# A change to a kernel

A Trainium2 kernel in Tile. Each change is traced through the code before it is run; then its result is given, and at the end why.

## The inputs

From the reference program:

~~~python
D_MODEL = 1024
BATCH = 1
SEQ = 512
DEPTH = 1
D_HEAD = 64
NSA_HEADS = 8
NSA_KV_HEADS = 2
NSA_GROUP = NSA_HEADS // NSA_KV_HEADS
D_NSA = NSA_HEADS * D_HEAD
D_KV = NSA_KV_HEADS * D_HEAD
N_BRANCH = 3
N_GATES = NSA_HEADS * N_BRANCH
CMP_BLOCK = 32
CMP_STRIDE = 16
CMP_HIDDEN = 256
SEL_BLOCK = 64
SEL_TOPK = 16
WINDOW = 512
Q_BLOCK = 64
GMLP_GROUPS = 8
GMLP_GROUP_DIM = 64
D_GMLP = GMLP_GROUPS * GMLP_GROUP_DIM
CHUNK = 128
D_MIX = D_NSA + D_GMLP
D_PROJ = D_NSA + 6 * D_KV + N_GATES + 2 * D_GMLP
SPLITS = (D_NSA, D_NSA + D_KV, D_NSA + 2 * D_KV, D_NSA + 3 * D_KV, D_NSA + 4 * D_KV, D_NSA + 5 * D_KV, D_NSA + 6 * D_KV, D_NSA + 6 * D_KV + N_GATES)
REL_BUCKETS = 32
REL_MAX_DIST = 128
D_FF = 2816
CONV_WIDTH = 3
EPS = 1e-6
NEG_INF = -1e30
FORCED_SCORE = 1e4
_first_inputs = first_inputs
_narrow_inputs = first_inputs
DEPTH_2 = 2
CHUNK_2 = 64
Q_BLOCK_2 = 128
ROPE_THETA = 10000.0
RMS_EPS = 1e-6
A_HEADS = D_MODEL // 128
A_HEAD_DIM = 64
IDX_HEADS = 8
def setup_inputs(seed=0):
    out = dict(first_inputs(seed))
    for name, value in second_inputs(seed + 1).items():
        if name != "x":
            out[name + "_2"] = value
    for name, value in third_inputs(seed + 2).items():
        if name != "x":
            out[name + "_3"] = value
    return out
def setup_inputs(seed=0):
    import zlib
    import numpy as np
    out = dict(_drawn_inputs(seed))
    spreads = {}
    factors = {'cmp_b1_k': 3.767, 'k_norm_cmp': 2.838}
    for name, (base, spread) in spreads.items():
        noise = np.random.default_rng([zlib.crc32(name.encode()), seed]).standard_normal(out[name].shape)
        drawn = base * np.exp(spread * noise) if base else spread * noise
        out[name] = jnp.asarray(drawn.astype(out[name].dtype))
    for name, factor in factors.items():
        out[name] = (out[name] * factor).astype(out[name].dtype)
    return out
~~~

## The kernel

This version passes the check below. Parts that the changes do not touch are left out, as marked.

~~~python
import math
from collections import deque
from contextlib import ExitStack
from functools import partial
import numpy as np
import concourse.bacc as bacc
import concourse.bass as bass
import concourse.tile as tile
from concourse import mybir
from concourse.bass_utils import run_bass_kernel_spmd
F32 = mybir.dt.float32
F32R = mybir.dt.float32r
# ... lines 13 to 17 left out
P = 128
T = 512
KT = 8
NT = 4
# ... lines 22 to 49 left out
def prep(i):
# ... lines 51 to 72 left out
    kc, vc, ks, vs, kw, vw = (w[:, 512 + 128 * j : 640 + 128 * j] for j in range(6))
# ... lines 74 to 99 left out
    for s in "kv":
        d.add("pe" + s, np.tile(i["cmp_pe_" + s][0].T, (2, 1)))
# ... lines 102 to 109 left out
    sb = np.repeat(i["sgu_b"][0].reshape(4, 2, 1, P), 64, axis=2).transpose(1, 2, 0, 3).reshape(P, 512)
    a["b1_sgub"] = np.ascontiguousarray(sb)
    a["b1_c"], a["b1_d"], a["b1_e"] = c.array(), d.array(), e.array()
    for l in range(2):
        w = i["w_in_2"][l]
        qa, ka, va, iq, ik, iw, qb, kb, vb = np.split(w, np.cumsum([512, 512, 512, 256, 32, 8, 512, 512])[:8], axis=1)
        n = f"b2{l}_"
        a[n + "win"] = kpieces(np.concatenate([iq, ik, ik, ik, ik, qa, ka, qb, kb], 1))
        a[n + "wtA"] = kmajor(np.concatenate([iw, va[:, :256]], 1))
        a[n + "wtB"] = kmajor(va[:, 256:])
        a[n + "wtC"] = np.concatenate([kmajor(vb[:, :256]), kmajor(vb[:, 256:])], 1)
        a[n + "wout"] = kpieces(i["w_out_2"][l])
# ... lines 122 to 134 left out
    for dim in (64, 32):
        inv = np.float32(10000.0) ** (-np.arange(0, dim, 2, dtype=np.float32) / np.float32(dim))
        ang = (np.arange(T, dtype=np.float32)[:, None] * inv[None, :]).T
# ... lines 138 to 140 left out
    cm = np.zeros((P, T), np.float32)
# ... lines 142 to 144 left out
    z, xbc, dt, qkv, gz, ga, gb, gs, gg = np.split(
# ... lines 146 to 168 left out
class Build:
    def __init__(self, tc, aps, offs, ctx):
        self.tc, self.nc, self.aps, self.offs = tc, tc.nc, aps, offs
        self.ctx = ctx
# ... lines 173 to 179 stand in the diff
    def t(self, shape, tag=None, bufs=None, dt=F32, name="t"):
        nm = self.n(name)
        return self.sb.tile(shape, dt, name=nm, tag=tag or nm, bufs=bufs or 1)
    def make_slots(self, n):
        self.slots = deque(range(n))
        self.rings = {}
        self.owned = {}
    def t512(self, dt=F32, name="t"):
        k = self.slots.popleft()
        v = self.t([P, T], tag=f"slot{k}", dt=dt, name=name)
        self.owned[id(v)] = (v, k)
        return v
    def free(self, *items):
        for it in items:
            if isinstance(it, (list, tuple)):
                self.free(*it)
            elif it is not None:
                self.slots.append(self.owned.pop(id(it))[1])
    def tmp(self, dt=F32, name="tmp"):
        return self.t([P, T], tag="tmp", bufs=self.TMP, dt=dt, name=name)
    def set_ring(self, **kinds):
        for kind, n in kinds.items():
            self.slots.extend(self.rings.pop(kind, ()))
            if n:
                self.rings[kind] = deque(self.slots.popleft() for _ in range(n))
    def r512(self, kind, dt=F32):
        ring = self.rings[kind]
        ring.rotate(-1)
        return self.t([P, T], tag=f"slot{ring[-1]}", dt=dt, name=kind)
    def small(self, n, dt=F32, name="sm"):
        return self.t([P, n], tag=f"small{n}", bufs=8 if n <= 8 else 2, dt=dt, name=name)
    def banks(self, **kinds):
        self.bank = {k: deque(v) for k, v in kinds.items()}
    def pst(self, kind="mm", name="p"):
        ring = self.bank[kind]
        ring.rotate(-1)
        return self.ps.tile([P, T], F32, name=self.n(name), tag=f"bank{ring[-1]}", bufs=1)
# ... lines 217 to 220 left out
    def load_pack(self, name, shared=None):
        ap = self.aps[name]
        if shared is not None:
            shared.append(self.t512(name="pack"))
# ... lines 225 to 229 left out
    def load_piece(self, ap):
        nc = self.nc
        n = ap.shape[1]
        raw = self.t([P, 1024], tag="wraw", bufs=self.WR, name="wraw")[:, :n]
        nc.sync.dma_start(raw, ap)
        hi, lo = (self.t([P, 1024], tag=tg, bufs=self.WS, dt=F32R, name=tg)[:, :n] for tg in ("whi", "wlo"))
        nc.scalar.copy(hi, raw)
        nc.vector.tensor_tensor(lo, raw, hi.bitcast(F32), op=ALU.subtract)
        return hi, lo
    def split(self, src, name="s", tiles=None):
        hi = self.t512(F32R, name + "h") if tiles is None else tiles[0]
        lo = self.t512(F32R, name + "l") if tiles is None else tiles[1]
        self.nc.scalar.copy(hi, src)
# ... lines 243 to 279 stand in the diff
    def scores(self, q, k, qt, masks, mx, sm):
        nc = self.nc
        n = P * (qt + 1)
        out = [self.pst("s", "s") for _ in range(2)]
# ... lines 284 to 290 stand in the diff
            nc.vector.tensor_tensor_reduce(
                t[:, :n], out[g][:, :n], masks[g], 1.0, 3e38, op0=ALU.add, op1=ALU.min, accum_out=mx[:, g : g + 1]
            )
            nc.scalar.activation(
                t[:, :n], t[:, :n], AF.Exp, bias=mx[:, g : g + 1], scale=-1.0, accum_out=sm[:, g : g + 1]
            )
            tb.append(t)
        return tb
    def turned(self, t, qt):
        nc = self.nc
        n = P * (qt + 1)
# ... lines 302 to 308 stand in the diff
    def rsqrt(self, y, v):
        nc = self.nc
        n = v.shape[-1]
        ti = self.t([P, n], tag=f"rsi{n}", bufs=2, dt=I32, name="rsi")
# ... lines 313 to 315 left out
        for _ in range(3):
            nc.vector.scalar_tensor_tensor(u, v, -0.5, y, op0=ALU.mult, op1=ALU.mult)
            nc.vector.tensor_tensor(u, u, y, op=ALU.mult)
            nc.vector.scalar_tensor_tensor(y, u, 1.5, y, op0=ALU.add, op1=ALU.mult)
# ... lines 320 to 326 stand in the diff
        self.nc.vector.tensor_copy(e, cols.unsqueeze(3).to_broadcast([P, NT, 2, 64]))
        return self.bcast_cols(lambda tt: e[:, tt].rearrange("p h d -> p (h d)"), tag)
    def stat(self, scale=None, ways=1):
        return {"acc": [], "n": 0, "scale": scale, "ways": ways}
    def stat_add(self, st, k, src):
        nc = self.nc
        scale = 1.0 if st["scale"] is None else st["scale"][:, k : k + 1]
        accs, i = st["acc"], st["n"] % st["ways"]
        if len(accs) <= i:
            accs.append(self.t512(name="sqacc"))
            nc.scalar.activation(accs[i], src, AF.Square, scale=scale)
        else:
            sq = self.tmp(name="sq")
            nc.scalar.activation(sq, src, AF.Square, scale=scale)
            eng = nc.vector if i else nc.gpsimd
            eng.tensor_tensor(accs[i], accs[i], sq, op=ALU.add)
        st["n"] += 1
    def col_sums(self, *accs):
# ... lines 345 to 351 stand in the diff
        return ps[:, :NT]
    def stat_end(self, st):
        v = self.small(4)
        self.nc.vector.tensor_scalar(v, self.col_sums(*st["acc"]), 1.0 / 1024, EPS, op0=ALU.mult, op1=ALU.add)
        self.free(st["acc"])
        r = self.t([P, NT], tag="rcol", bufs=4, name="rcol")
        self.rsqrt(r, v)
        return r
    def bcast_row(self, r):
        pb = self.bcast_cols(lambda tt: r[:, tt : tt + 1].to_broadcast([P, P]))
# ... lines 362 to 364 left out
    def norm_in(self, x, g, hi, lo):
        self.nc.scalar.activation(hi, x, AF.Copy, scale=g)
        self.nc.vector.scalar_tensor_tensor(lo, x, g, hi.bitcast(F32), op0=ALU.mult, op1=ALU.subtract)
    def xg_tiles(self):
        return [(self.t512(F32R, "xh"), self.t512(F32R, "xl")) for _ in range(KT)]
    def block1(self, x, B, first, g_next, stats):
        nc, C = self.nc, self.C
        self.banks(mm=(0, 1, 2), at=(3, 4), hd=(5,), rel=(6,), qss=(7,))
        self.set_ring(cmp=4)
        win, wtok, wv = self.aps["b1_win"], self.aps["b1_wtok"], self.aps["b1_wv"]
        st = self.stat(ways=2)
        xg = self.xg_tiles()
        for k in range(KT):
            self.norm_in(x[k], B["g_attn"][:, k : k + 1], *xg[k])
        second = self.load_piece(win[1])
        for k in range(KT):
# ... lines 381 to 384 left out
        rcol = self.stat_end(st)
        rbc = self.bcast_row(rcol)
        def proj(m, piece=None):
            ps = self.lin_T(win[m], xg, piece=piece)
# ... lines 389 to 391 left out
        qk, pss = [], self.pst("qss", "qss")
        def proj_qk(m):
            qk.append(proj(2 + m))
            sq = self.tmp(name="qsq")
            nc.scalar.activation(sq, qk[m], AF.Square)
            for tt in range(NT):
                nc.tensor.matmul(
                    pss[:, tt * 12 + 2 * m : tt * 12 + 2 * m + 2], sq[:, tt * P : (tt + 1) * P], C["blk2"],
                    start=True, stop=True,
                )
        def windows(src, s):
            pe = D["pe" + s]
            j2 = lambda ap: ap.rearrange("p (j n) -> p j n", j=8)
            blk = [j2(self.r512("cmp")) for _ in range(2)]
# ... lines 406 to 414 left out
            return [self.split(b.rearrange("p j n -> p (j n)"), "blk") for b in blk]
        hts = []
        def hidden(blk, s):
            ps = self.pst("hd", "hid")
            w1 = self.aps["b1_cw1" + s]
            for c in range(4):
                w = self.load_piece(w1[:, c * 1024 : (c + 1) * 1024])
                for j in range(4):
                    jj = c * 4 + j
                    b = [p[:, jj % 8 * 64 : jj % 8 * 64 + 64] for p in blk[jj // 8]]
                    self.mm3(ps[:64, :256], b, [p[:, j * 256 : (j + 1) * 256] for p in w], jj == 0, jj == 15)
# ... lines 426 to 429 left out
            pt = self.pst("hd", "hT")
            for j in range(2):
                nc.tensor.transpose(pt[:, j * 64 : (j + 1) * 64], h2[:, j * P : (j + 1) * P], C["ident"][:64, :64])
# ... lines 433 to 444 left out
        ps = self.pst("hd", "kcmp")
# ... lines 446 to 451 left out
        ps = self.pst("hd", "kcss")
# ... lines 453 to 458 left out
        ps = self.pst("hd", "kcb")
        nc.tensor.matmul(ps[:, :64], rk[:64].to_broadcast([64, P]), C["ident"][:64, :64], start=True, stop=True)
# ... lines 461 to 527 left out
        qs, ks = [], []
# ... lines 529 to 535 left out
        self.banks(mm=(0, 1, 2), at=(3, 4), hd=(5,), rel=(6, 7))
        for qt in range(NT):
            nv = 8 * qt + 7
            for g in range(2):
                ps = self.pst("rel", "sc")
                hs, ts, ns = slice(64 * g, 64 * g + 64), slice(qt * P, (qt + 1) * P), slice(32 * g, 32 * g + nv + 1)
# ... lines 542 to 547 left out
                mx = self.small(4)
# ... lines 549 to 554 left out
                sm = self.small(4)
                for r in range(4):
                    nc.scalar.activation(
                        pc[:, r, :nv], pc[:, r, :nv], AF.Exp, bias=mx[:, r : r + 1], scale=-1.0,
                        accum_out=sm[:, r : r + 1],
# ... lines 560 to 568 left out
                pt = self.pst("hd", "pcT")
                nc.tensor.transpose(pt[:, :P], pc.rearrange("p r n -> p (r n)"), C["ident"])
# ... lines 571 to 573 left out
        ss, g2 = self.small(4), []
# ... lines 575 to 587 left out
        for tt in range(NT):
# ... lines 589 to 623 left out
        mix = [None] * KT
        self.banks(mm=(0, 1), s=(2, 3, 4), tr=(5, 6), o=(7,), at=(2, 3, 4))
        self.set_ring(cmp=0, stile=6, pts=6)
        for r in range(4):
            O = self.pst("o", "O")
            for g in range(2):
                nc.tensor.matmul(O[64 * g : 64 * g + 64], vpad[:, g, r], pcT[g], start=True, stop=False)
            for br in range(2):
                for qt in range(NT):
                    N = P * (qt + 1)
                    mx, sm, f = self.small(2), self.small(2), self.small(2)
                    tb = self.scores(
                        qs[r], ks[br], qt, [strip[4 * g + r][:, 384 - P * qt :] for g in range(2)], mx, sm
                    )
                    nc.vector.reciprocal(f, sm)
                    gsel = gate[:, qt].rearrange("p (g r b) -> p g r b", g=2, b=3)[:, :, r, 1 + br]
                    nc.vector.tensor_tensor(f, f, gsel, op=ALU.mult)
                    pts = []
                    for g in range(2):
                        nc.vector.tensor_scalar(tb[g][:, :N], tb[g][:, :N], f[:, g : g + 1], None, op0=ALU.mult)
                        pts.append(self.turned(tb[g], qt))
                    for kt in range(qt + 1):
                        for g in range(2):
                            nc.tensor.matmul(
                                O[64 * g : 64 * g + 64, qt * P : N],
                                vtok[kt][:, br * P + 64 * g : br * P + 64 * g + 64], pts[g][:, kt * P : (kt + 1) * P],
                                start=False, stop=br == 1 and qt == 3 and kt == 3,
                            )
            self.free(qs[r], strip[r], strip[4 + r])
            mix[r] = self.split(O, "o")
# ... lines 654 to 657 left out
            else:
                ms = ((0, 1, 2), (3, 4, 5), (6, 7))[r - 1]
                self.out_proj(x, self.aps["b1_wout"][:, :, 512:], mix[4:], None, [], ms)
        self.free(ks, pcT, vtk, vps, mix[4:])
        self.set_ring(stile=0, pts=0)
        mix = mix[:4]
        st = self.stat()
        hg = self.out_proj(x, self.aps["b1_wout"][:, :, :512], mix, B["g_ffn"], [st])
        self.free(mix)
# ... lines 667 to 669 left out
        def ff(f):
            cv = []
            for h in range(2):
# ... lines 673 to 676 left out
                o = self.tmp(name="cv")
                nc.scalar.activation(
                    o, up, AF.Identity, scale=cw(2), bias=B["conv_b"][:, 2 * f + h : 2 * f + h + 1]
                )
                for j in (1, 2):
                    late = o[:, j:]
                    nc.vector.scalar_tensor_tensor(late, up[:, : T - j], cw(2 - j), late, op0=ALU.mult, op1=ALU.add)
                cv.append(o)
            nc.scalar.activation(cv[1], cv[1], AF.Silu)
            nc.vector.tensor_tensor(cv[0], cv[0], cv[1], op=ALU.mult)
            return self.split(cv[0], "act")
# ... lines 688 to 690 left out
    def rope(self, ps, dim, cs, sn):
        nc = self.nc
        o, t = (self.r512("rope") for _ in range(2))
        nc.scalar.copy(o, ps)
        for p in range(0, P, dim):
            for a, b in ((p, p + dim // 2), (p + dim // 2, p)):
                nc.scalar.dma_start(t[a : a + dim // 2], o[b : b + dim // 2])
        nc.gpsimd.tensor_tensor(o, o, cs, op=ALU.mult)
        nc.vector.tensor_tensor(t, t, sn, op=ALU.mult)
        nc.gpsimd.tensor_tensor(o, o, t, op=ALU.add)
        return o
# ... lines 702 to 708 stand in the diff
        rbc = self.bcast_row(rcol)
        def table(name):
            t = self.t512(name="tab")
            nc.sync.dma_start(t, self.aps[name])
            nc.vector.tensor_tensor(t, t, rbc, op=ALU.mult)
            return t
# ... lines 715 to 722 stand in the diff
            nc.vector.tensor_scalar(
# ... lines 724 to 731 stand in the diff
            nc.vector.match_replace(sc, m8, sc, -3e38)
        for qt in range(1, NT):
            N = P * (qt + 1)
            sc = self.t512(name="isc")
            msl.append(sc)
# ... lines 737 to 743 stand in the diff
                else:
                    r = self.tmp(name="relu")
                    nc.scalar.activation(r[:, :N], ps[:, :N], AF.Relu)
                    nc.vector.scalar_tensor_tensor(sc[:, :N], r[:, :N], w, sc[:, :N], op0=ALU.mult, op1=ALU.add)
            nc.gpsimd.memset(sc[:64, N - 64 : N], -BIG)
            masks.append(sc[:, :N])
            top += [partial(top8, sc[:, :N]) for _ in range(16)]
            top.append(
# ... lines 752 to 762 stand in the diff
                A["wtC"][:, c * 2048 : (c + 1) * 2048], 256, xg,
                lambda tt, ps: nc.scalar.activation(
                    vB[tt][:, c * 256 : (c + 1) * 256], ps, AF.Copy, scale=rcol[:, tt : tt + 1]
                ),
            )
        lam_init = 0.8 - 0.6 * math.exp(-0.3 * l)
        lp = self.tmp(name="lam")
        nc.sync.dma_start(lp[:, :256], self.aps[f"b2{l}_lam"])
        nc.vector.tensor_tensor(lp[:, :128], lp[:, :128], lp[:, 128:256], op=ALU.mult)
        ls, nlam = self.small(2), self.t([P, 1], tag="nlam", bufs=2, name="nlam")
        nc.vector.tensor_reduce(ls, lp[:, :128].rearrange("p (a d) -> p a d", a=2), axis=AX.X, op=ALU.add)
        le = self.small(2)
        nc.scalar.activation(le, ls, AF.Exp)
# ... lines 776 to 864 stand in the diff
        st2 = self.stat()
        hg = self.out_proj(x, A["wout"][:, :, :512], mix, G[f"g_ffn{l}"], [st2])
        self.free(mix)
        rbc2 = self.bcast_row(self.stat_end(st2))
        return self.ffn(x, lambda f: self.swiglu(A["wup"], f, hg, rbc2), A["wdn"], hg, rbc2, g_next, stats)
    def conv4(self, m, ps, rbc, Q, out):
        nc = self.nc
        up = self.r512("cv")
        nc.vector.tensor_tensor(up, ps, rbc, op=ALU.mult)
        cw = lambda j: Q["cw"][:, 4 * m + j : 4 * m + j + 1]
        nc.scalar.activation(out, up, AF.Copy, scale=cw(3))
        for j in (1, 2, 3):
            late = out[:, j:]
            nc.vector.scalar_tensor_tensor(late, up[:, : T - j], cw(3 - j), late, op0=ALU.mult, op1=ALU.add)
# ... lines 879 to 883 left out
    def block3(self, x, xg, rcol, Q, g_next, stats):
        nc, C = self.nc, self.C
        mm = nc.tensor.matmul
        win = self.aps["b3_win"]
        c4 = lambda ap: ap.rearrange("p (c i) -> p c i", c=NT)
        ts = lambda tt: slice(tt * P, (tt + 1) * P)
        per_head = lambda ap, h: ap[:, :, h].unsqueeze(2).to_broadcast([P, NT, P])
        self.banks(mm=(0, 1), at=(2, 3), kk=(4, 5), ss=(6,), lv=(7,))
        self.set_ring(row=3, cv=3)
        rows = self.tc.dram_tile([56, T], F32, name="rows")
        rbc = self.bcast_row(rcol)
        def spread(r, c0=0):
            t = self.r512("row")
            full = rows[:, :]
            nc.sync.dma_start(t[:, c0:], bass.AP(full.tensor, full.offset + r * T + c0, [[0, P], [1, T - c0]]))
            return t
        def to_rows(cols, n, r0):
            ps = self.pst("at", "rows")
            for tt in range(NT):
                nc.tensor.transpose(ps[:n, ts(tt)], cols[:, tt], C["ident"])
            t = self.tmp(name="rowt")[:n]
            nc.scalar.copy(t, ps[:n])
            nc.sync.dma_start(rows[r0 : r0 + n, :], t)
        ps = self.pst("at")
        wh, wl = self.load_piece(self.aps["b3_wsm"])
        for k in range(KT):
            s = slice(k * 32, (k + 1) * 32)
            self.mm3(ps[:32], (wh[:, s], wl[:, s]), xg[k], k == 0, k == KT - 1)
        raw = self.tmp(name="sv")[:32]
        nc.scalar.copy(raw, ps[:32])
        ps = self.pst("at", "svT")
        for tt in range(NT):
            nc.tensor.transpose(ps[:, tt * 32 : tt * 32 + 32], raw[:, ts(tt)], C["ident"][:32, :32])
        as_cols = lambda t, n: t[:, : NT * n].rearrange("p (t c) -> p t c", t=NT)
        csl = [self.t512(name="cols") for _ in range(2)]
# ... lines 919 to 921 left out
        v, y, zz, z2 = (as_cols(self.tmp(name="sv"), n) for n in (32, 24, 24, 24))
        nc.vector.tensor_tensor(
            v, as_cols(ps, 32), rcol.unsqueeze(2).to_broadcast([P, NT, 32]), op=ALU.mult
        )
        nc.scalar.activation(betac, v[:, :, 24:], AF.Tanh, scale=0.5)
        nc.vector.tensor_scalar(betac, betac, 0.5, 0.5, op0=ALU.mult, op1=ALU.add)
        ea = self.small(24)
        nc.scalar.activation(ea, Q["alog"], AF.Exp)
        v = v[:, :, :24]
        all4 = lambda ap: ap.unsqueeze(1).to_broadcast([P, NT, 24])
        nc.vector.tensor_tensor(v, v, all4(Q["dtb"]), op=ALU.add)
        nc.scalar.activation(y, v, AF.Abs)
        nc.scalar.activation(y, y, AF.Exp, scale=-1.0)
        nc.vector.tensor_scalar(zz, y, 2.0, None, op0=ALU.add)
        nc.vector.reciprocal(zz, zz)
# ... lines 937 to 948 left out
        ps = self.pst("at", "cum")
# ... lines 950 to 956 left out
        ps = self.pst("at", "last")
        mm(cols(ps), C["ident"][:, 127:128].to_broadcast([P, P]), cum2, start=True, stop=True)
        nc.vector.tensor_tensor(eend, cols(ps), cumc, op=ALU.subtract)
# ... lines 960 to 977 left out
        AT, pss = {}, self.pst("ss", "kss")
        for h in range(8):
            k = self.conv4(8 + h, self.lin_T(win[8 + h], xg), rbc, Q, self.t512(name="k"))
            nc.sync.dma_start(dK[h], k)
            sq = self.tmp(name="ksq")
# ... lines 983 to 1043 left out
        def levels(h):
            Th, TTh = half_T[h]
            T3, TT3, A3 = c4(Th), c4(TTh), c4(AT[h])
            xs = self.tmp(name="xlev")
# ... lines 1048 to 1099 left out
        self.banks(mm=(0, 1), at=(2,), tr=(3,), o=(4, 6), yo=(5, 7))
# ... lines 1101 to 1117 left out
        for g in range(2):
            Bg, Cg = BC[g], BC[2 + g]
            xs = xsg[4 * g : 4 * g + 4]
            pt = self.pst("tr", "Bt")
            for tt in range(NT):
                nc.tensor.transpose(pt[:, ts(tt)], Bg[:, ts(tt)], C["ident"])
# ... lines 1124 to 1132 left out
            for tt in range(NT):
                pt = self.pst("tr", "xt")
                for m in range(4):
                    nc.tensor.transpose(pt[:, m * P : (m + 1) * P], xs[m][:, ts(tt)], C["ident"])
# ... lines 1137 to 1195 left out
        self.banks(mm=(0, 1), at=(4,), tr=(2, 3), pv=(5, 6), lv=(5, 6), o=(7,))
# ... lines 1197 to 1205 left out
        def delta(h, q, vt, zt):
            TT3 = c4(TT[h])
            kn, em, ge = self.t512(name="kn"), self.t512(name="em"), spread(40 + h, P)
            nc.sync.dma_start(kn, dK[h])
            nc.sync.dma_start(em, dE[h])
            pt = self.pst("tr", "vt")
            for tt in range(NT):
                nc.tensor.transpose(pt[:, ts(tt)], vt[:, ts(tt)], C["ident"])
            vb, kbe, kd = vt, self.t512(name="kbe"), self.t512(name="kd")
            nc.vector.tensor_tensor(c4(vb), c4(pt), per_head(vbs, h), op=ALU.mult)
            pt = self.pst("tr", "kt")
            for tt in range(NT):
                nc.tensor.transpose(pt[:, ts(tt)], kn[:, ts(tt)], C["ident"])
# ... lines 1219 to 1223 left out
            qk = em
            nc.vector.tensor_tensor(qk, ps, em, op=ALU.mult)
            sq = self.tmp(name="qsq")
# ... lines 1227 to 1235 left out
            O = self.pst("o", "O")
            S, ss = None, self.small(4)
            for tt in range(NT):
# ... lines 1239 to 1246 left out
                if tt < 3:
# ... lines 1248 to 1256 left out
                    S = S2
# ... lines 1258 to 1262 left out
            oT = self.tmp(name="oT")
            nc.vector.tensor_tensor(c4(oT), c4(O), r.unsqueeze(2).to_broadcast([P, NT, P]), op=ALU.mult)
            pt = self.pst("tr", "oT")
            for tt in range(NT):
                nc.tensor.transpose(pt[:, ts(tt)], oT[:, ts(tt)], C["ident"])
# ... lines 1268 to 1277 left out
        for m in range(KT):
# ... lines 1279 to 1285 left out
        for h in range(8):
# ... lines 1287 to 1289 left out
            if h >= 3:
                gates.append(gate(60 + len(gates)))
        while len(gates) < 8:
            gates.append(gate(60 + len(gates)))
        self.set_ring(row=0, cv=0)
        mg = []
        for m in range(KT):
# ... lines 1297 to 1299 left out
            pt = self.tmp(name="part")
            nc.sync.dma_start(pt, dP[m])
            nc.gpsimd.tensor_tensor(t, t, pt, op=ALU.add)
            mg.append(self.scaled(t, 0.5, "mg"))
        self.free(yg, xg, rbc, gates, csl)
        st2 = self.stat()
        hg = self.out_proj(x, self.aps["b3_wout"], mg, Q["g_ffn"], [st2])
# ... lines 1307 to 1311 left out
    def swiglu(self, w, f, hg, rbc):
        nc = self.nc
        pg = self.lin_T(w[2 * f], hg)
        g = self.tmp(name="g")
# ... lines 1316 to 1320 left out
        return self.split(g, "act")
    def ffn(self, x, ff, wdn, hg, rbc, g_next, stats):
        h = FF // 2
        act = [ff(f) for f in range(h)]
        self.out_proj(x, wdn[:, :, : h * P], act, None, [])
# ... lines 1326 to 1328 left out
        r = self.out_proj(x, wdn[:, :, h * P :], act, g_next, stats)
        self.free(act)
        return r
    def out_proj(self, x, w, xs, g, stats, ms=range(KT)):
        nc = self.nc
        hg = []
        for m in ms:
            ps = self.lin_T(w[m], xs)
            nc.vector.tensor_tensor(x[m], x[m], ps, op=ALU.add)
            if g is not None:
                t = (self.t512(F32R, "xh"), self.t512(F32R, "xl"))
                self.norm_in(x[m], g[:, m : m + 1], *t)
                hg.append(t)
            for st in stats:
                self.stat_add(st, m, x[m])
        return hg
    def gelu2(self, x, out):
        nc = self.nc
        nc.scalar.activation(out, x, AF.Square)
        nc.vector.scalar_tensor_tensor(out, out, 1.0 / 0.044715, x, op0=ALU.add, op1=ALU.mult)
# ... lines 1349 to 1357 stand in the diff
        b.TMP, b.WR, b.WS = 4, 4, 3
        b.banks(mm=(0, 1), at=(2, 3, 4), s=(2, 3, 4), tr=(5, 6), o=(7,))
        nc = tc.nc
        b.make_slots(NS)
        x = [b.t([P, T], name=f"x{k}") for k in range(KT)]
        if stage in (1, 3):
            B = b.load_pack("b1_c")
            first = b.load_piece(aps["b1_win"][0])
            for k in range(KT):
                nc.sync.dma_start(x[k], aps["xT"][:, k])
            b.C, G, Q = (b.load_pack(n) for n in ("cst", "b2_c", "b3_c"))
            st = b.stat()
            xg = b.block1(x, B, first, G["g_mix0"], [st])
        else:
            b.C, G, Q = (b.load_pack(n) for n in ("cst", "b2_c", "b3_c"))
            for k in range(KT):
                nc.sync.dma_start(x[k], aps["xT"][:, k])
        if stage == 2:
            st = b.stat()
            xg = b.xg_tiles()
            for k in range(KT):
                b.norm_in(x[k], G["g_mix0"][:, k : k + 1], *xg[k])
                b.stat_add(st, k, x[k])
        if stage in (2, 3):
            st1 = b.stat()
            xg = b.block2(0, x, xg, st, G, G["g_mix1"], [st1])
            st2 = b.stat()
            gfm = b.t([P, KT], name="gfm")
            nc.vector.tensor_tensor(gfm, G["g_final"], Q["g_mix"], op=ALU.mult)
            st3 = b.stat(G["g_final"])
            xg = b.block2(1, x, xg, st1, G, gfm, [st2, st3])
            r1 = b.stat_end(st2)
            v, r2 = b.small(4), b.small(4)
# ... lines 1391 to 1397 left out
            for k in range(KT):
                nc.vector.scalar_tensor_tensor(x[k], x[k], G["g_final"][:, k : k + 1], rbc, op0=ALU.mult, op1=ALU.mult)
            b.free(rbc)
        if stage in (3, 4):
            if stage == 4:
                st = b.stat()
                xg = b.xg_tiles()
                for k in range(KT):
                    b.norm_in(x[k], Q["g_mix"][:, k : k + 1], *xg[k])
# ... lines 1407 to 1409 left out
            b.block3(x, xg, r2, Q, None, [st])
            rbc = b.bcast_row(b.stat_end(st))
            for k in range(KT):
                nc.vector.scalar_tensor_tensor(x[k], x[k], Q["g_out"][:, k : k + 1], rbc, op0=ALU.mult, op1=ALU.mult)
        for k in range(KT):
            nc.sync.dma_start(out[:, k], x[k])
def kernel(**inputs):
    arrays, offs = prep(inputs)
    nc = bacc.Bacc("TRN2", target_bir_lowering=False, num_devices=1)
    aps, feed = {}, {}
    for name, a in arrays.items():
        feed["in_" + name] = a
        aps[name] = nc.dram_tensor("in_" + name, a.shape, mybir.dt.from_np(a.dtype), kind="ExternalInput").ap()
    out = nc.dram_tensor("out_y", (P, KT, T), F32, kind="ExternalOutput").ap()
    with tile.TileContext(nc) as tc:
        build(tc, aps, offs, out)
    r = run_bass_kernel_spmd(nc, [feed], core_ids=[0])
    y = np.asarray(r.results[0]["out_y"])
    return np.ascontiguousarray(y.transpose(2, 1, 0).reshape(1, T, KT * P))
~~~

## The check

Each version is built for the chip and then run in the instruction-level simulator with its race detector on. The run must end, and the outputs must be finite and agree with the reference within bounds. A version can fail by a data race, a semaphore race, a deadlock, NaN or inf, wrong values, a read of memory that it has not written, or a refusal by the build. The simulator fills memory that was never written with NaN and refuses most reads of bytes that still belong to an earlier tile. Tile gives a tile its slot at its first write; tiles of one tag take their slots in the order in which the code first writes them, while other ready work may be reordered; a deadlock over slots is found when the kernel is built.

## Change 1, to the kernel above

~~~diff
--- before.py
+++ after.py
@@ -173,7 +173,13 @@
         self.uid = 0
         self.sb = ctx.enter_context(tc.tile_pool(name="sb", bufs=1))
         self.ps = ctx.enter_context(tc.tile_pool(name="ps", bufs=1, space=PSUM))
-        self.nsplit = 0
+        self.pinned = False
+    def pe(self, ins):
+        return self.tc.keep_in_program_order(ins) if self.pinned else ins
+    def mm(self, *a, **k):
+        self.pe(self.nc.tensor.matmul(*a, **k))
+    def tp(self, *a):
+        self.pe(self.nc.tensor.transpose(*a))
     def n(self, s):
         self.uid += 1
         return f"{s}_{self.uid}"
@@ -243,37 +249,50 @@
         self.nc.vector.tensor_tensor(lo, src, hi.bitcast(F32), op=ALU.subtract)
         return hi, lo
     def lin_T(self, ap, xs, tag="mm", piece=None):
+        return last_of(self.lin_steps(ap, xs, tag, piece))
+    def lin_steps(self, ap, xs, tag="mm", piece=None):
         nk = len(xs)
-        out = self.pst(tag)
+        out = None
         k = 0
         while k < nk:
             c = min(8, nk - k)
             wh, wl = piece or self.load_piece(ap[:, k * P : (k + c) * P])
+            out = out or self.pst(tag)
             for j in range(c):
                 s = slice(j * P, (j + 1) * P)
                 self.mm3(out, (wh[:, s], wl[:, s]), xs[k + j], k + j == 0, k + j == nk - 1)
+                yield out
             k += c
-        return out
-    def lin_tok(self, ap, n, xs, done):
+    def lin_tok(self, *args):
+        last_of(self.tok_steps(*args))
+    def tok_steps(self, ap, n, xs, done, wide=1):
         c = 1024 // n
-        pieces = [self.load_piece(ap[:, k * n : min(k + c, KT) * n]) for k in range(0, KT, c)]
-        mm = self.nc.tensor.matmul
-        for tt in range(NT):
-            ps = self.pst("mm")[:, :n]
-            ts = slice(tt * P, (tt + 1) * P)
-            for k in range(KT):
-                wh, wl = pieces[k // c]
-                s = slice((k % c) * n, (k % c + 1) * n)
-                mm(ps, xs[k][0][:, ts], wh[:, s], start=k == 0, stop=False)
-                mm(ps, xs[k][0][:, ts], wl[:, s], start=False, stop=False)
-                mm(ps, xs[k][1][:, ts], wh[:, s], start=False, stop=k == KT - 1)
-            done(tt, ps)
+        mm = self.mm
+        for t0 in range(0, NT, wide):
+            pss = [self.pst("mm")[:, :n] for _ in range(wide)]
+            for k0 in range(0, KT, c):
+                kn = min(c, KT - k0)
+                if t0 == 0:
+                    pieces = [] if k0 == 0 else pieces
+                    pieces.append(self.load_piece(ap[:, k0 * n : (k0 + kn) * n]))
+                wh, wl = pieces[k0 // c]
+                for tt, ps in enumerate(pss, t0):
+                    ts = slice(tt * P, (tt + 1) * P)
+                    for k in range(k0, k0 + kn):
+                        s = slice((k - k0) * n, (k - k0 + 1) * n)
+                        mm(ps, xs[k][0][:, ts], wh[:, s], start=k == 0, stop=False)
+                        mm(ps, xs[k][0][:, ts], wl[:, s], start=False, stop=False)
+                        mm(ps, xs[k][1][:, ts], wh[:, s], start=False, stop=k == KT - 1)
+                        if k % 2:
+                            yield
+            for tt, ps in enumerate(pss, t0):
+                done(tt, ps)
     def scaled(self, o, scale, name):
         t = self.t512(F32R, name + "h"), self.t512(F32R, name + "l")
         self.norm_in(o, scale, *t)
         return t
     def mm3(self, out, w, x, start=True, stop=True):
-        mm = self.nc.tensor.matmul
+        mm = self.mm
         mm(out, w[0], x[0], start=start, stop=False)
         mm(out, w[0], x[1], start=False, stop=False)
         mm(out, w[1], x[0], start=False, stop=stop)
@@ -284,7 +303,7 @@
         for c, (i, j) in enumerate(((0, 0), (0, 1), (1, 0))):
             for g in range(2):
                 hs = slice(64 * g, 64 * g + 64)
-                nc.tensor.matmul(out[g][:, :n], q[i][hs, qt * P : n], k[j][hs, :n], start=c == 0, stop=c == 2)
+                self.mm(out[g][:, :n], q[i][hs, qt * P : n], k[j][hs, :n], start=c == 0, stop=c == 2)
         tb = []
         for g in range(2):
             t = self.r512("stile")
@@ -302,7 +321,7 @@
         pt = self.pst("tr", "tr")
         for kt in range(qt + 1):
             ks = slice(kt * P, (kt + 1) * P)
-            nc.tensor.transpose(pt[:, ks], t[:, ks], self.C["ident"])
+            self.tp(pt[:, ks], t[:, ks], self.C["ident"])
         o = self.r512("pts")
         nc.scalar.copy(o[:, :n], pt[:, :n])
         return o
@@ -320,7 +339,7 @@
     def bcast_cols(self, col_of_tt, tag="at"):
         ps = self.pst(tag, "bc")
         for tt in range(NT):
-            self.nc.tensor.matmul(ps[:, tt * P : (tt + 1) * P], col_of_tt(tt), self.C["ident"], start=True, stop=True)
+            self.mm(ps[:, tt * P : (tt + 1) * P], col_of_tt(tt), self.C["ident"], start=True, stop=True)
         return ps
     def bcast_pairs(self, cols, tag="at"):
         e = self.tmp(name="bexp").rearrange("p (t h d) -> p t h d", t=NT, h=2)
@@ -345,7 +364,7 @@
         ps = self.pst("at", "ss")
         for tt in range(NT):
             for i, a in enumerate(accs):
-                self.nc.tensor.matmul(
+                self.mm(
                     ps[:, tt : tt + 1], a[:, tt * P : (tt + 1) * P], self.C["ones"],
                     start=i == 0, stop=i == len(accs) - 1,
                 )
@@ -702,7 +721,7 @@
     def block2(self, l, x, xg, st, G, g_next, stats):
         nc, C = self.nc, self.C
         A = {k: self.aps[f"b2{l}_{k}"] for k in ("win", "wtA", "wtB", "wtC", "wout", "wup", "wdn")}
-        self.banks(mm=(0, 1), s=(2, 3, 4), tr=(5,), o=(6, 7), at=(7,))
+        self.banks(mm=(0, 1, 5, 6), s=(2, 3, 4), at=(7,))
         self.set_ring(stile=6, pts=4, rope=4)
         cmask = self.load_t512("b2_cmask")
         rcol = self.stat_end(st)
@@ -715,8 +734,11 @@
         ci, si, cs, sn = (table(n) for n in ("b2_cos32", "b2_sin32", "b2_cos64", "b2_sin64"))
         self.free(rbc)
         rotated = lambda m, dim, c, s: self.rope(self.lin_T(A["win"][m], xg), dim, c, s)
-        idx = [self.split(rotated(m, 32, ci, si), "idx") for m in range(3)]
+        idx = [self.split(rotated(m, 32, ci, si), "idx") for m in (2, 0, 1)]
         self.free(ci, si)
+        heads = lambda q, k: (
+            self.scaled(rotated(q, 64, cs, sn), -0.125, "q"), self.split(rotated(k, 64, cs, sn), "k")
+        )
         vA = [self.t512(name="vA") for _ in range(NT)]
         iw = self.t([P, NT, 8], tag="iw", bufs=2, name="iw")
         def doneA(tt, ps):
@@ -724,8 +746,10 @@
                 iw[:, tt], ps[:, :8], rcol[:, tt : tt + 1], 1.0 / 16, op0=ALU.mult, op1=ALU.mult
             )
             nc.scalar.activation(vA[tt][:, :256], ps[:, 8:264], AF.Copy, scale=rcol[:, tt : tt + 1])
-        self.lin_tok(A["wtA"], 264, xg, doneA)
-        masks, msl, top, last = [cmask[:, 384:]], [], [], [None]
+        self.lin_tok(A["wtA"], 264, xg, doneA, 4)
+        order = [(11, 15), (12, 16), (13, 17), (14, 18), (3, 7), (4, 8), (5, 9), (6, 10)]
+        qk = {0: heads(*order[0])}
+        masks, msl, top = [cmask[:, 384:]], [], []
         def top8(sc):
             m8 = self.t([P, 8], tag="m8", bufs=4, name="m8")
             nc.vector.max(m8, sc)
@@ -737,7 +761,7 @@
             for h in range(8):
                 hs = slice(32 * (h % 4), 32 * (h % 4) + 32)
                 ps = self.pst("s", "is")
-                self.mm3(ps[:, :N], [p[hs, qt * P : N] for p in idx[h // 4]], [p[hs, :N] for p in idx[2]])
+                self.mm3(ps[:, :N], [p[hs, qt * P : N] for p in idx[1 + h // 4]], [p[hs, :N] for p in idx[0]])
                 w = iw[:, qt, h : h + 1]
                 if h == 0:
                     nc.vector.tensor_scalar(sc[:, :N], ps[:, :N], 0.0, w, op0=ALU.max, op1=ALU.mult)
@@ -752,11 +776,7 @@
                 partial(nc.vector.tensor_scalar, sc[:, :N], sc[:, :N], -2e38, BIG, op0=ALU.is_gt, op1=ALU.mult)
             )
         self.free(idx)
-        heads = lambda q, k: (
-            self.scaled(rotated(q, 64, cs, sn), -0.125, "q"), self.split(rotated(k, 64, cs, sn), "k")
-        )
         mix = [None] * KT
-        qk = [heads(11, 15)]
         vB = [self.t512(name="vB") for _ in range(NT)]
         for c in range(2):
             self.lin_tok(
@@ -776,89 +796,129 @@
         nc.vector.scalar_tensor_tensor(nlam, le[:, 1:2], -lam_init, le[:, :1], op0=ALU.add, op1=ALU.subtract)
         gsub = self.t([P, 1], tag="gsub", bufs=2, name="gsub")
         nc.vector.tensor_scalar(gsub, G[f"g_sub{l}"], 1.0 - lam_init, None, op0=ALU.mult)
-        def attend_diff(h, q, k):
-            O = self.pst("o", "O")
-            s0, ss = self.small(4), self.small(4)
-            sq = self.tmp(name="osq")
-            for qt in range(NT):
-                N, ts = P * (qt + 1), slice(qt * P, (qt + 1) * P)
-                mx, sm, f = self.small(2), self.small(2), self.small(1)
-                tb = self.scores(q, k, qt, [cmask[:, T - N :]] * 2, mx, sm)
-                nc.vector.reciprocal(f, sm[:, 1:2])
-                nc.vector.scalar_tensor_tensor(f, f, nlam, sm[:, :1], op0=ALU.mult, op1=ALU.mult)
-                last[0] = nc.vector.scalar_tensor_tensor(
-                    tb[0][:, :N], tb[1][:, :N], f, tb[0][:, :N], op0=ALU.mult, op1=ALU.add
+        self.banks(mm=(0, 1), s=(2, 3, 4), tr=(5,), o=(6, 7), at=(7,))
+        state, tails, at = {}, [], [0]
+        def diff_scores(u, qt):
+            N = P * (qt + 1)
+            if qt == 0:
+                state[u] = self.small(4), self.small(4), self.tmp(name="osq")
+            mx, sm, f = self.small(2), self.small(2), self.small(1)
+            tb = self.scores(*qk[u], qt, [cmask[:, T - N :]] * 2, mx, sm)
+            nc.vector.reciprocal(f, sm[:, 1:2])
+            nc.vector.scalar_tensor_tensor(f, f, nlam, sm[:, :1], op0=ALU.mult, op1=ALU.mult)
+            nc.vector.scalar_tensor_tensor(tb[0][:, :N], tb[1][:, :N], f, tb[0][:, :N], op0=ALU.mult, op1=ALU.add)
+            nc.gpsimd.tensor_copy(state[u][0][:, qt : qt + 1], sm[:, :1])
+            return tb[:1]
+        def diff_values(u, qt, pts):
+            if qt == 0:
+                O[u] = self.pst("o", "O")
+            s0, ss, sq = state[u]
+            ts = slice(qt * P, (qt + 1) * P)
+            for kt in range(qt + 1):
+                self.mm(
+                    O[u][:, ts], pts[0][:, kt * P : (kt + 1) * P], vB[kt][:, u * P : (u + 1) * P],
+                    start=kt == 0, stop=kt == qt,
                 )
-                nc.gpsimd.tensor_copy(s0[:, qt : qt + 1], sm[:, :1])
-                pts = self.turned(tb[0], qt)
-                for kt in range(qt + 1):
-                    nc.tensor.matmul(
-                        O[:, ts], pts[:, kt * P : (kt + 1) * P], vB[kt][:, h * P : (h + 1) * P], start=kt == 0, stop=kt == qt
-                    )
-                nc.scalar.activation(sq[:, ts], O[:, ts], AF.Square, accum_out=ss[:, qt : qt + 1])
-            self.free(q, k)
+            nc.scalar.activation(sq[:, ts], O[u][:, ts], AF.Square, accum_out=ss[:, qt : qt + 1])
+            if qt < 3:
+                return
             v, r = self.small(4), self.small(4)
             nc.vector.scalar_tensor_tensor(v, s0, EPS, s0, op0=ALU.mult, op1=ALU.mult)
             nc.vector.scalar_tensor_tensor(v, ss, 1.0 / 128, v, op0=ALU.mult, op1=ALU.add)
             self.rsqrt(r, v)
             c4 = lambda ap: ap.rearrange("p (c i) -> p c i", c=NT)
             ob = self.tmp(name="ob")
-            nc.vector.tensor_tensor(c4(ob), c4(O), r.unsqueeze(2).to_broadcast([P, NT, P]), op=ALU.mult)
-            pt = self.pst("tr", "oT")
-            for qt in range(NT):
-                ts = slice(qt * P, (qt + 1) * P)
-                nc.tensor.transpose(pt[:, ts], ob[:, ts], C["ident"])
-            mix[4 + h] = self.scaled(pt, gsub, "o")
-        def attend_sparse(m, q, k, O, qts):
-            for qt in qts:
-                N = P * (qt + 1)
-                mx, sm, f = self.small(2), self.small(2), self.small(2)
-                tb = self.scores(q, k, qt, [masks[qt]] * 2, mx, sm)
-                nc.vector.reciprocal(f, sm)
-                pts = []
+            nc.vector.tensor_tensor(c4(ob), c4(O[u]), r.unsqueeze(2).to_broadcast([P, NT, P]), op=ALU.mult)
+            def tail():
+                pt = self.pst("tr", "oT")
+                for qt in range(NT):
+                    ts = slice(qt * P, (qt + 1) * P)
+                    self.tp(pt[:, ts], ob[:, ts], C["ident"])
+                mix[4 + u] = self.scaled(pt, gsub, "o")
+            tails.append((at[0] + TA, tail))
+        def sparse_scores(u, qt):
+            N = P * (qt + 1)
+            mx, sm, f = self.small(2), self.small(2), self.small(2)
+            tb = self.scores(*qk[u], qt, [masks[qt]] * 2, mx, sm)
+            nc.vector.reciprocal(f, sm)
+            for g in range(2):
+                nc.vector.tensor_scalar(tb[g][:, :N], tb[g][:, :N], f[:, g : g + 1], None, op0=ALU.mult)
+            return tb
+        def sparse_values(u, qt, pts):
+            m = u - 4
+            if qt == 0:
+                O[u] = self.pst("o", "O")
+            for kt in range(qt + 1):
                 for g in range(2):
-                    nc.vector.tensor_scalar(tb[g][:, :N], tb[g][:, :N], f[:, g : g + 1], None, op0=ALU.mult)
-                    pts.append(self.turned(tb[g], qt))
-                for kt in range(qt + 1):
-                    for g in range(2):
-                        nc.tensor.matmul(
-                            O[64 * g : 64 * g + 64, qt * P : N], vA[kt][:, (2 * m + g) * 64 : (2 * m + g + 1) * 64],
-                            pts[g][:, kt * P : (kt + 1) * P], start=kt == 0, stop=kt == qt,
-                        )
+                    self.mm(
+                        O[u][64 * g : 64 * g + 64, qt * P : (qt + 1) * P],
+                        vA[kt][:, (2 * m + g) * 64 : (2 * m + g + 1) * 64],
+                        pts[g][:, kt * P : (kt + 1) * P], start=kt == 0, stop=kt == qt,
+                    )
             if qt == 3:
-                self.free(q, k)
-                mix[m] = self.split(O, "o")
-        order = [(11, 15), (12, 16), (13, 17), (14, 18), (3, 7), (4, 8), (5, 9), (6, 10)]
-        out_a = lambda ms: self.out_proj(x, A["wout"][:, :, 512:], mix[4:], None, [], ms)
-        for u in range(8):
-            if u < 7:
-                qk.append(heads(*order[u + 1]))
-            if u == 6:
-                self.free(xg, cs, sn)
-            if u < 4:
-                attend_diff(u, *qk[u])
-                if u == 0:
-                    for f in top[:34]:
-                        f()
-                elif u == 3:
-                    with self.tc.issue_after(last[0].ins):
-                        for f in top[34:]:
-                            f()
-            elif u == 5:
-                Os = [self.pst("o", "O") for _ in range(2)]
-                for qts in (range(3), [3]):
-                    for m in range(2):
-                        attend_sparse(m, *qk[4 + m], Os[m], qts)
-            elif u > 5:
-                attend_sparse(u - 4, *qk[u], self.pst("o", "O"), range(NT))
-            if u == 3:
+                mix[m] = self.split(O[u], "o")
+        def heads_steps(u):
+            qk[u] = []
+            for i, m in enumerate(order[u]):
+                for j, ps in enumerate(self.lin_steps(A["win"][m], xg)):
+                    if j == KT - 1:
+                        o = self.rope(ps, 64, cs, sn)
+                        qk[u].append(self.split(o, "k") if i else self.scaled(o, -0.125, "q"))
+                    yield
+        def filling():
+            for u in (1, 2, 4, 5, 3, 6, 7):
+                if u == FB:
+                    yield from self.tok_steps(
+                        A["wtB"], 256, xg,
+                        lambda tt, ps: nc.scalar.activation(vA[tt][:, 256:], ps, AF.Copy, scale=rcol[:, tt : tt + 1]),
+                    )
+                yield from heads_steps(u)
+            self.free(xg, cs, sn)
+            for m in range(KT):
+                for j, ps in enumerate(self.lin_steps(A["wout"][m][:, 512:], mix[4:])):
+                    if j == 3:
+                        nc.vector.tensor_tensor(x[m], x[m], ps, op=ALU.add)
+                    yield
+        fill = filling()
+        done_f = [0]
+        def feed(n):
+            for _ in range(n):
+                if done_f[0] >= 128 and None in mix[4:]:
+                    return
+                if next(fill, 0) != 0:
+                    done_f[0] += 1
+        plan = [tuple(map(int, p)) for p in PLAN.split()]
+        O, tbs = {}, {}
+        def scores(j):
+            if j < len(plan):
+                u, qt = plan[j]
+                while u not in qk or len(qk[u]) < 2:
+                    feed(1)
+                tbs[j] = (diff_scores if u < 4 else sparse_scores)(u, qt)
+                if qt == 3:
+                    self.free(qk[u])
+        self.pinned = True
+        for j in range(LA):
+            scores(j)
+        feed(F0)
+        for j, (u, qt) in enumerate(plan):
+            want = F0 + (j + 1) * (160 - F0) // len(plan) - done_f[0]
+            scores(j + LA)
+            for f in top[TC[j] : TC[j + 1]]:
+                f()
+            feed(want // 3)
+            pts = []
+            for t in tbs.pop(j):
+                pts.append(self.turned(t, qt))
+                feed(want // 3)
+            at[0] = j
+            while tails and tails[0][0] <= j:
+                tails.pop(0)[1]()
+            feed(F0 + (j + 1) * (160 - F0) // len(plan) - done_f[0])
+            (diff_values if u < 4 else sparse_values)(u, qt, pts)
+            if (u, qt) == (3, 3):
                 self.free(vB)
-                self.lin_tok(
-                    A["wtB"], 256, xg,
-                    lambda tt, ps: nc.scalar.activation(vA[tt][:, 256:], ps, AF.Copy, scale=rcol[:, tt : tt + 1]),
-                )
-            if u >= 5:
-                out_a(((), (0, 1, 2), (3, 4, 5), (6, 7))[u - 4])
+        self.pinned = False
         self.free(vA, msl, cmask, mix[4:])
         self.set_ring(stile=0, pts=0, rope=0)
         mix = mix[:4]
@@ -1349,9 +1409,16 @@
         nc.scalar.activation(out, out, AF.Tanh, scale=0.044715 * GELU_C)
         nc.vector.scalar_tensor_tensor(out, out, 1.0, x, op0=ALU.add, op1=ALU.mult)
         return out
+def last_of(steps):
+    for r in steps:
+        pass
+    return r
 def bass_strided(ap, dims):
     return bass.AP(ap.tensor, ap.offset, [list(ap.ap[0])] + [list(d) for d in dims])
 NS = 66
+PLAN = "00 01 02 03 10 11 12 13 20 21 22 23 40 41 42 50 51 52 30 31 32 33 43 53 60 61 62 63 70 71 72 73"
+TC = [min(51, 2 * j + j // 3) for j in range(33)]
+FB, F0, LA, TA, T0 = 6, 16, 2, 3, 3
 def build(tc, aps, offs, out, stage=3, x0=None):
     with ExitStack() as ctx:
         b = Build(tc, aps, offs, ctx)
~~~

### Trace

1. The hunks, in order.
 - `__init__`: adds `pinned`, `pe`, `mm`, `tp`. TensorE instructions go through `keep_in_program_order` while `pinned` is true.
 - `lin_T`/`lin_steps`: now a generator, and its bank is taken after the piece load.
 - `lin_tok`/`tok_steps`: a generator with `wide` accumulators in `mm` banks and tags `whi`/`wlo`.
 - `mm3`, `scores`, `turned`, `bcast_cols`, `col_sums`: the same operations through `self.mm`/`self.tp`.
 - block2 head: banks `mm=(0,1,5,6)`, `s=(2,3,4)`, `at=(7,)`. The `idx` order becomes (2,0,1), and `doneA` runs with `wide` 4.
 - Index scores: `idx[1 + h // 4]` against `idx[0]`.
 - Attention: banks reset to `mm=(0,1)`, `s=(2,3,4)`, `tr=(5,)`, `o=(6,7)`, `at=(7,)`. Work follows `PLAN`, with fillers, lookahead 2, delayed tails, and top-k steps spread by `TC`.
 - Module end: `last_of`, `PLAN`, `TC`, constants.

2. Wide token projection. For `wtA`, n=264 gives c=1024//264=3, so pieces start at k0=0, 3, 6 with kn=3, 3, 2 and at most 792 columns. `pss` takes four banks from (0,1,5,6), all distinct. Each row is 264 fp32 = 1056 bytes, inside a 2 KiB bank. Every bank has one group, `start=k == 0`, `stop=k == KT - 1`. Three pieces fit WS=3. For n=256, c=4 and two pieces stay live over four `tt`. Only the one fill generator loads pieces in the pinned phase, so this closes.

3. Index renaming. `idx[0]` now holds old `idx[2]` (the key), and `idx[1 + h // 4]` holds old 0 or 1. The new uses match, so this closes.

4. Filler count. `heads_steps` yields 2*8=16. Seven units give 112, `wtB` gives 4*4=16, total 128. `wout` gives 8*4=32, total 160, which is the constant in the loop. The last `done` of `wtB` runs on resumption after its final yield, inside the first step of unit 6, before `qk[6]` is complete. `feed` holds at 128 while `None in mix[4:]`, so `mix[4:]` is full when `lin_steps` receives it. The last feed asks for 160 minus `done_f`, and each `x[m]` is added once. Closed.

5. Slots out of 66. Held in the attention phase: xg 16, rings 6+4+4=14, cmask 1, cs/sn 2, vA 4, msl 3, vB 4, total 44. Around j=18, `qk` of units 4, 5 and 3 is live (12), with three finished `mix` pairs (6): 62. At j=19 `scores(21)` frees unit 3's four; at j=20 `scores(22)` frees unit 4's before unit 6's first half arrives at step 104. `popleft` does not run dry in this phase.

6. Score rings. `scores(j+2)` takes two `stile` slots out of 6, so steps j, j+1, j+2 fill the ring, and the reused pair belongs to j-1, already turned. `pts` takes at most 2 of 4 per trip, read by the values that follow. `tmp` has 4 slots: `osq` spans a unit and `ob` three further trips, at most about 2 together. `small4` has 8, with s0, ss, v, r of two units at most. These close.

7. Do the `o` banks suffice for the plan? Output tiles are taken in `if qt == 0: O[u] = self.pst("o", "O")` and last used at qt=3. Indices in `PLAN`:
 - 00–03 at 0–3, 10–13 at 4–7, 20–23 at 8–11
 - 40 41 42 at 12–14, 50 51 52 at 15–17
 - 30 31 32 33 at 18–21, 43 at 22, 53 at 23
 The ring starts (6,7); `rotate(-1)` then `ring[-1]` gives 6 first. So O[0]=6, O[1]=7, O[2]=6, O[4]=7 (j=12), O[5]=6 (j=15), O[3]=7 (j=18).
 At j=18, O[4] is unfinished: `sparse_values(4, 3)` writes its last columns at j=22, and `mix[m] = self.split(O[u], "o")` reads it after that. The tag is `bank7` with `bufs=1`, so O[3] gets its slot at its first write only once O[4] is released.

8. Can reordering rescue step 7? `self.pinned = True` precedes the loop, and both values routines use `self.mm`. The j=18 matmul into O[3] must therefore go before the j=22 matmul into O[4]. The first waits for the release of O[4], and that release waits for the second: a cycle. Three output tiles are live on two banks, so the other bank offers no way out: O[5] on bank 6 lasts to j=23. Independently of the pin, `pts` has 4 slots. Trips 18–21 take one each and j=22 reuses j=18's, which is not free until the O[3] matmul reads it. The cycle holds there too.

9. Top-k timing. `top` has 17 entries per mask: masks[1] done at 17, masks[2] at 34, masks[3] at 51. Before `scores(j + LA)` at trip j, TC[j] entries are issued.
 - (4,1), index 13, j=11: TC=22+3=25 ≥ 17, closed.
 - (4,2), index 14, j=12: TC=24+4=28 < 34.
 - (4,3), index 22, j=20: TC=46 < 51; (5,3), index 23, j=21: TC=49 < 51.
 These scores add `masks[qt]` while it still holds index scores partly replaced by -3e38, not the 0/BIG mask. Dependency tracking keeps program order, so the reads are ordered but of unfinished content. Values would be wrong if the kernel ran.

10. Delayed tails. Unit 3's `ob` is written at j=21 and its tail is due at 24, when `done_f` can be 16+25*144//32=128. The guard opens after it, so this closes.

11. Weighing. Two faults stand. The unfinished masks need a run to show. The `bank7` cycle between O[3] and O[4] is fixed by program order on TensorE and single-buffer tags, holds on every schedule, and is met when slots are assigned during the build. The body of `keep_in_program_order` is not printed, but the `pts` ring closes the cycle without it. The forecast is a deadlock found at build.

Verdict before the run: it deadlocks (chance of passing: 3 in 100).

### Result

The version deadlocked.

~~~text
DeadlockException: Deadlock detected!
Tile whi_1896_8651 (needed by I-8653, InstTensorCopy from kernel.py::242) is waiting for a slot of tag 'whi' of pool 'sb' (bufs=3); all of that tag's slots are held by whi_1800_8274, whi_1831_8391, whi_1861_8509.
Tile wraw_1967_8919 (needed by I-8920, InstDMACopy from kernel.py::240) is waiting for a slot of tag 'wraw' of pool 'sb' (bufs=4); all of that tag's slots are held by wraw_1895_8649, wraw_1929_8773, wraw_1937_8803, wraw_1952_8859.
Tile O_1814_8331 (needed by I-8332, InstMatmult from kernel.py::180) is waiting for a slot of tag 'bank7' of pool 'ps' (bufs=1); all of that tag's slots are held by O_1711_7904.
If the tiles on a line above must be live at the same time, raise bufs= for their tag or give some of them another tag.
  line 1491, in kernel: with tile.TileContext(nc) as tc:
~~~

## Trying a fix

Step 7 found it: `O_1814_8331`, unit 3's output tile, waits for `bank7`, held by `O_1711_7904`, unit 4's; the `whi` and `wraw` lines are the blocked weight queue behind it. Put unit 3 before unit 4 in `PLAN` and in the filler; give step 9's late masks a denser `TC`.

~~~diff
--- before.py
+++ after.py
@@ -867,5 +867,5 @@
                     yield
         def filling():
-            for u in (1, 2, 4, 5, 3, 6, 7):
+            for u in (1, 2, 3, 4, 5, 6, 7):
                 if u == FB:
                     yield from self.tok_steps(
@@ -1417,6 +1417,6 @@
     return bass.AP(ap.tensor, ap.offset, [list(ap.ap[0])] + [list(d) for d in dims])
 NS = 66
-PLAN = "00 01 02 03 10 11 12 13 20 21 22 23 40 41 42 50 51 52 30 31 32 33 43 53 60 61 62 63 70 71 72 73"
-TC = [min(51, 2 * j + j // 3) for j in range(33)]
+PLAN = "00 01 02 03 10 11 12 13 20 21 22 23 30 31 32 33 40 41 42 50 51 52 43 53 60 61 62 63 70 71 72 73"
+TC = [min(51, 8 * j // 3) for j in range(33)]
 FB, F0, LA, TA, T0 = 6, 16, 2, 3, 3
 def build(tc, aps, offs, out, stage=3, x0=None):
~~~

Units now alternate banks 6 and 7, and each bank's previous output ends before its next begins. Masks 2 and 3 are read at trips 16 and 20, where `TC` gives 42 against 34 and 51 against 51. Slots peak near 58 of 66, and every unit's heads are ready before its scores. The remaining risk is a second fault in omitted lines or in the unprinted pinning helper; the recount makes a pass likely. Chance of passing: 88 in 100.

The patched version passed the check.

The run confirms that the patched version builds and passes the check; it was not run on a chip. The patch cures the fault. Of the two, only the new order in `PLAN` bears on the bank cycle: with the filler left as it was, `scores` would feed on until unit 3's heads are ready. Of step 9's late masks, the new `PLAN` alone mends mask 2, because (4,2) moves to trip 16, where the old `TC` already gives 37 against 34. Mask 3 needs the new `TC`, since the old one gives 46 of 51 at trip 20. No run tested either line alone. It gives up placing parts of units 4 and 5 ahead of unit 3. The forecast's "Slots peak near 58 of 66" is low: trip 24 holds 60, with units 6 and 7 complete and six `mix` pairs.

## Why change 1 failed

The deciding rule is one live tile for each single-buffer tag, so a two-bank ring carries at most two open outputs. It comes from the code and the message. The old loop kept to it, because unit 3's `attend_diff` ended before the pair `Os` was taken.

The second rule is that a mask must hold its final 0/BIG values before the scores that add it are issued. The old loop ran all of `top` by the end of u=3, before any sparse unit.

On a chip. The build stops while the instructions are being ordered, so no program exists and nothing reaches a chip.

The trace in hindsight. The forecast was right, and step 7 decided it. Step 5 is false where it says unit 4 is freed at j=20 "before unit 6's first half arrives at step 104": by the end of j=19 the target is 16+20*144//32 = 106, so step 104 falls in trip 19. The count is then 62-4+2 = 60 of 66, so slots still suffice. Step 8's pin argument rests on the unprinted `keep_in_program_order`; its `pts` argument does not. Step 9's second fault was not run, but it recounts correctly. The patched version lacks it: `8 * j // 3` gives 42 before (4,2), and 51 before (4,3) and (5,3).

To carry over. When a change interleaves units by a plan string over a ring of single-buffer PSUM tags, list each unit's first write and last read in plan order, with the bank that the ring hands it, and check that the previous output on that bank is closed before the new one begins. Counting that no more are open than the ring has banks is needed but not enough, because the ring hands out banks in turn, whether or not they are free. Check at the same time that work spread by a second table is finished before its first reader in the plan.
